# A change to a kernel

A Trainium2 kernel in Tile. Each change is traced through the code before it is run; then its result is given, and at the end why.

## The inputs

From the reference program:

~~~python
D_MODEL = 1024
BATCH = 1
SEQ = 256
DEPTH = 2
D_FF = 2816
FFN_RESIDUAL_SCALE = 0.5
EPS = 1e-6
BLOCK_Q = 128
A_WIDTH = 512
A_CONV = 3
B_WIDTH = 512
B_CONV = 31
C_HEADS = 4
C_QK_DIM = 64
C_V_DIM = 2 * C_QK_DIM
C_QK_WIDTH = C_HEADS * 2 * C_QK_DIM
C_V_WIDTH = C_HEADS * C_V_DIM
D_HEADS = 8
D_HEAD_DIM = 64
D_WIDTH = D_HEADS * D_HEAD_DIM
N_BRANCHES = 4
IN_SPLITS = (A_WIDTH, A_WIDTH, A_WIDTH,
             2 * B_WIDTH,
             C_QK_WIDTH, C_QK_WIDTH, C_V_WIDTH,
             D_WIDTH, D_WIDTH, D_WIDTH, D_HEADS,
             N_BRANCHES * D_MODEL)
IN_WIDTH = sum(IN_SPLITS)
GRID_W = 64
ROPE_THETA = 10000.0
HEAD_DIM = 64
BLOCK = 128
WINDOW = 128
A_HEADS = 6
A_KV_HEADS = 2
B_HEADS = 6
B_KV_HEADS = 2
C_NOPE = 64
C_ROPE = 32
C_V = 64
C_Q_RANK = 192
C_KV_RANK = 128
A_W = A_HEADS * HEAD_DIM
A_KV_W = A_KV_HEADS * HEAD_DIM
B_W = B_HEADS * HEAD_DIM
B_KV_W = B_KV_HEADS * HEAD_DIM
C_W = C_HEADS * C_V
MIX_W = A_W + B_W + C_W
IN_COLS = 2656
def setup_inputs(seed=0):
    out = dict(first_inputs(seed))
    for name, value in second_inputs(seed + 1).items():
        if name != "x":
            out[name + "_2"] = value
    return out
def setup_inputs(seed=0):
    import zlib
    import numpy as np
    out = dict(_drawn_inputs(seed))
    spreads = {}
    factors = {'b_conv_b': 2.764,
     'b_ln_b': 5.746,
     'c_lam_k2': 8.0,
     'norm_g_2': 8.0,
     'a_q_norm_2': 8.0,
     'a_k_norm_2': 8.0,
     'b_sink_2': 8.0,
     'c_q_norm_2': 8.0,
     'c_kv_norm_2': 8.0,
     'final_g_2': 2.676}
    for name, (base, spread) in spreads.items():
        noise = np.random.default_rng([zlib.crc32(name.encode()), seed]).standard_normal(out[name].shape)
        drawn = base * np.exp(spread * noise) if base else spread * noise
        out[name] = __import__('jax').numpy.asarray(drawn.astype(out[name].dtype))
    for name, factor in factors.items():
        out[name] = (out[name] * factor).astype(out[name].dtype)
    return out
~~~

## The kernel

This version passes the check below. Parts that the changes do not touch are left out, as marked.

~~~python
import math
import concourse.bass as bass
import concourse.tile as tile
from concourse import mybir
from concourse._compat import with_exitstack
F32 = mybir.dt.float32
F32R = mybir.dt.float32r
BF16 = mybir.dt.bfloat16
AF = mybir.ActivationFunctionType
ALU = mybir.AluOpType
AX = mybir.AxisListType
PSUM = bass.MemoryType.PSUM
P = 128
DM = 1024
SEQ = 256
NTB = SEQ // P
KD = DM // P
DFF = 2816
DEPTH = 2
EPS = 1e-6
NEG = -1.0e30
BIG = 3.0e38
SUB_COLS = 1024
N_RAW = 4
N_SUB = 8
RATE = 0.8
WINDOW = 4
BRANCHES = ["a", "d", "b", "c"]
GATE_OFF = {"a": 5640, "b": 5640 + DM, "c": 5640 + 2 * DM, "d": 5640 + 3 * DM}
FF_PANELS = [(i * 512, 512) for i in range(DFF // 512)]
FF_LAST = (DFF // 512 * 512, DFF % 512)
MIX_PANELS = {
    "ac": (512, 512), "ax": (1024, 512), "ab": (0, 512), "bg": (2048, 512), "ba": (1536, 512),
    "dv": (5120, 512), "dq": (4096, 512), "dk": (4608, 512), "cq": (2560, 512), "ck": (3072, 512), "cv": (3584, 512),
}
TWO_PANELS = {
    "c1": (2048, 352), "aqk": (0, 512), "avg": (512, 512), "cg": (2400, 256), "bqk": (1024, 512), "bvg": (1536, 512),
}
OUT_ORDER = [6, 7, 0, 1, 2, 3, 4, 5]
class Stream:
    def __init__(self, nc, raw_p, sub_p):
        self.nc, self.raw_p, self.sub_p = nc, raw_p, sub_p
        self.subs = []
        self.first = {}
        self.chunks = {}
        self.raw = {}
        self.pair = {}
        self.next_raw = 0
        self.next_sub = 0
        self.used = 0
        self.free = 0
    def plan(self, key, parts, chunks, order=None):
        n = sum(c for _, c in parts)
        order = order or list(range(chunks))
        ks = 1 if order != sorted(order) else max(1, min(chunks, SUB_COLS // n))
        self.first[key] = (len(self.subs), ks)
        self.chunks[key] = chunks
        for i in range(0, chunks, ks):
            self.subs.append((parts, order[i], min(ks, chunks - i), n))
    def _load(self, j):
        parts, k0, ks, n = self.subs[j]
        t = self.raw_p.tile([P, SUB_COLS], F32, tag="raw", name="raw")
        v = t[:, : ks * n].rearrange("p (k n) -> p k n", n=n)
        c = 0
        for src, m in parts:
            rows = src[k0 * P : (k0 + ks) * P, :]
            self.nc.sync.dma_start(out=v[:, :, c : c + m], in_=rows.rearrange("(k p) n -> p k n", p=P))
            c += m
        self.raw[j] = t
    def load(self, upto):
        while self.next_raw <= min(upto, len(self.subs) - 1):
            self._load(self.next_raw)
            self.next_raw += 1
    def _split(self):
        j = self.next_sub
        self.next_sub += 1
        self.load(j + N_RAW - 1)
        _, _, ks, n = self.subs[j]
        src = self.raw.pop(j)[:, : ks * n]
        hi = self.sub_p.tile([P, SUB_COLS], F32R, tag="whi", name="whi")
        lo = self.sub_p.tile([P, SUB_COLS], F32R, tag="wlo", name="wlo")
        self.nc.scalar.copy(hi[:, : ks * n], src)
        self.nc.vector.tensor_tensor(out=lo[:, : ks * n], in0=src, in1=hi[:, : ks * n].bitcast(F32), op=ALU.subtract)
        self.pair[j] = (hi, lo)
    def ahead(self):
        while self.next_sub < min(self.free + N_SUB, len(self.subs)):
            self._split()
        self.free = self.used
    def get(self, key, k):
        f, ks = self.first[key]
        j = f + k // ks
        while self.next_sub <= j:
            self._split()
        n = self.subs[j][3]
        hi, lo = self.pair[j]
        o = (k % ks) * n
        return hi[:, o : o + n], lo[:, o : o + n]
    def done(self, key, k):
        f, ks = self.first[key]
        j = f + k // ks
        if (k + 1) % ks == 0 or k + 1 == self.chunks[key]:
            assert j == self.used
            self.pair.pop(j)
            self.used = j + 1
@with_exitstack
def encoder_kernel(ctx, tc, I, C, out, upto=None):
    nc = tc.nc
    V, S, G, T = nc.vector, nc.scalar, nc.gpsimd, nc.tensor
    def pool(name, bufs, space=None):
        if space is None:
            return ctx.enter_context(tc.tile_pool(name=name, bufs=bufs))
        return ctx.enter_context(tc.tile_pool(name=name, bufs=bufs, space=space))
    W = Stream(nc, pool("raw", N_RAW), pool("sub", N_SUB))
# ... lines 114 to 128 left out
    def t2(nm, w=512, dt=F32):
        return t2_p.tile([P, w], dt, tag="t2", name=nm)
    def small(nm, w=1):
        return s_p.tile([P, w], F32, tag=nm, name=nm)
    def tb(t):
        return slice(t * P, (t + 1) * P)
    def acc_ps(nm):
        return ps_acc.tile([P, 512], F32, tag="acc", name=nm)
    def mm_ps():
        return ps_mm.tile([P, 512], F32, tag="mm", name="mm")
    nhalf = c_p.tile([P, 8], F32, name="nhalf")
    V.memset(nhalf, -0.5)
    ident = c_p.tile([P, P], F32, name="ident")
    h = [h_p.tile([P, DM], F32, name=f"h{t}") for t in range(NTB)]
    def cols(w, c0, n):
        return (w[:, c0 : c0 + n], n)
    def plan_ffn(l, w):
        g, u, d = I[f"ffn{w}_w_gate"][l], I[f"ffn{w}_w_up"][l], I[f"ffn{w}_w_down"][l]
        for i, (c0, n) in enumerate(FF_PANELS):
            W.plan((l, w, "g", i), [cols(g, c0, n)], KD)
            W.plan((l, w, "u", i), [cols(u, c0, n)], KD)
        W.plan((l, w, "gu"), [cols(g, *FF_LAST), cols(u, *FF_LAST)], KD)
        W.plan((l, w, "d"), [cols(d, 0, DM)], DFF // P)
    for l in range(DEPTH):
        plan_ffn(l, 1)
        for nm, (c0, n) in MIX_PANELS.items():
            W.plan((l, "m", nm), [cols(I["w_in"][l], c0, n)], KD)
        for b in BRANCHES:
            for i in range(2):
                W.plan((l, "m", "g" + b, i), [cols(I["w_in"][l], GATE_OFF[b] + 512 * i, 512)], KD)
                W.plan((l, "m", "o" + b, i), [cols(I[b + "_w_out"][l], 512 * i, 512)], 4)
        W.plan((l, "m", "wo"), [cols(I["w_o"][l], 0, DM)], KD)
        plan_ffn(l, 2)
    for l in range(DEPTH):
        for nm, (c0, n) in TWO_PANELS.items():
            W.plan((l, "s", nm), [cols(I["w_in_2"][l], c0, n)], KD)
        W.plan((l, "s", "wo"), [cols(I["w_out_2"][l], 0, DM)], KD, order=OUT_ORDER)
    clock = [0]
    later = []
    work = []
    filler = []
    purse = [0.0]
    ready = set()
    def defer(fn, d=3):
        later.append((clock[0] + d, fn))
    def step(q, w):
        try:
            cost, d = next(w[2])
            w[0] = clock[0] + d
            return cost
        except StopIteration:
            q.remove(w)
            return 0.0
    def start(name, gens):
        work.extend([0, name, g] for g in gens)
    def slot():
        clock[0] += 1
        W.ahead()
        due = [x for x in later if x[0] <= clock[0]]
        later[:] = [x for x in later if x[0] > clock[0]]
        for _, fn in due:
            fn()
        purse[0] = min(purse[0] + RATE, 2 * RATE)
        for w in list(work[:WINDOW]):
            if purse[0] > 0 and w[0] <= clock[0]:
                purse[0] -= step(work, w)
        while filler and purse[0] > 0:
            purse[0] -= step(filler, filler[0])
    def finish(name):
        for q in (filler, work):
            while True:
                mine = [w for w in q if w[1] == name][:WINDOW]
                if not mine:
                    break
                for w in mine:
                    step(q, w)
    def flush():
        while later:
            later.pop(0)[1]()
    def bcast(src, n, pl, tag):
        t = pl.tile([P, n], F32, tag=tag, name=tag)
        nc.sync.dma_start(out=t, in_=src.partition_broadcast(P))
        return t
    def rpow(ms, w=1, tag="rstd", n=1.0, more=None):
        m = small(tag + "m", w)
        if more is not None:
            V.tensor_scalar(out=m, in0=ms, scalar1=more, scalar2=EPS, op0=ALU.add, op1=ALU.add)
        else:
            V.tensor_scalar(out=m, in0=ms, scalar1=1.0 / n, scalar2=EPS, op0=ALU.mult, op1=ALU.add)
        r = small(tag, w)
        G.tensor_tensor(out=r, in0=m, in1=nhalf[:, :w], op=ALU.pow)
        return r
    def sumsq(src, w, scale=1.0, acc=None):
        j = t2("junk", DM, BF16)
        if acc is None:
            acc = small("ss")
        S.activation(j[:, :w], src, AF.Square, scale=scale, accum_out=acc)
        return acc
    def tr_ps():
        return ps_tr.tile([P, 512], F32, tag="tr", name="tr")
    def tr(p, src, n=4, w=P):
        for i in range(n):
            T.transpose(p[:w, i * P : (i + 1) * P], src[:, i * w : (i + 1) * w], ident)
    def c3(p, n):
        return p[:, : n * P].rearrange("p (c t) -> p c t", t=P)
    def heads(x, nh):
        return x.rearrange("p (h d) -> p h d", h=nh)
    def split_ps(p, hi, lo, scale=None):
        if scale is None:
            S.copy(hi, p)
            V.tensor_tensor(out=lo, in0=p, in1=hi.bitcast(F32), op=ALU.subtract)
        else:
            S.activation(hi, p, AF.Copy if isinstance(scale, float) else AF.Identity, scale=scale)
            V.scalar_tensor_tensor(out=lo, in0=p, scalar=scale, in1=hi.bitcast(F32), op0=ALU.mult, op1=ALU.subtract)
    def pair8(nm):
        return [b8_p.tile([P, KD, SEQ], F32R, tag="b8", name=nm + x) for x in "hl"] + [set()]
    def pair4(nm):
        t = b8_p.tile([P, 2, 4, SEQ], F32R, tag="b8", name=nm)
        return [t[:, 0], t[:, 1], set()]
    def to_T(src, X, t, c0=0, n=4, scale=None):
        p = tr_ps()
        tr(p, src, n)
        split_ps(c3(p, n), X[0][:, c0 : c0 + n, tb(t)], X[1][:, c0 : c0 + n, tb(t)], scale)
        X[2].update((c, t) for c in range(c0, c0 + n))
    def to_T32(src, dst, t):
        p = tr_ps()
        tr(p, src, 4)
        S.copy(dst[:, :, tb(t)], c3(p, 4))
    def start_norm(gvec):
        gB = bcast(gvec, DM, g_p, "g")
        X = pair8("u")
        rs = {}
        def go(t, d):
            x = x4_p.tile([P, DM], F32, tag="x4", name="xg")
            for i in range(2):
                sl = slice(i * 512, (i + 1) * 512)
                V.tensor_tensor(out=x[:, sl], in0=h[t][:, sl], in1=gB[:, sl], op=ALU.mult)
                fn = lambda sl=sl, i=i: to_T(x[:, sl], X, t, c0=4 * i)
                if d:
                    defer(fn, d + i)
                else:
                    fn()
            rs[t] = rpow(sumsq(h[t], DM, scale=1.0 / 32), tag=f"rs{t}")
        return X, rs, go
    def first_norm(gvec):
        g8 = c_p.tile([KD, P], F32, name="g8")
        nc.sync.dma_start(out=g8, in_=gvec.rearrange("(k p) -> k p", p=P))
        nc.sync.dma_start(out=ident, in_=C["ident"])
        gT = c_p.tile([P, KD], F32, name="gT")
        X = pair8("u")
        rs = {}
        def prep():
            p = tr_ps()
            T.transpose(p[:, 0:KD], g8, ident[:KD, :KD])
            V.tensor_copy(gT, p[:, 0:KD])
        def go(t):
            for c0 in (0, 4):
                p = tr_ps()
                tr(p, h[t][:, c0 * P : (c0 + 4) * P])
                for c in range(4):
                    k = c0 + c
                    split_ps(p[:, tb(c)], X[0][:, k, tb(t)], X[1][:, k, tb(t)], gT[:, k : k + 1])
                    X[2].add((k, t))
            rs[t] = rpow(sumsq(h[t], DM, scale=1.0 / 32), tag=f"rs{t}")
        return X, rs, prep, go
    def start_final():
        gB = bcast(I["final_g_2"], DM, g_p, "g")
        def go(t, d):
            x = x4_p.tile([P, DM], F32, tag="x4", name="xf")
            ms = []
            for i in range(2):
                sl = slice(i * 512, (i + 1) * 512)
                V.tensor_tensor(out=x[:, sl], in0=h[t][:, sl], in1=gB[:, sl], op=ALU.mult)
                ms.append(sumsq(h[t][:, sl], 512, scale=1.0 / 32, acc=small(f"ss{i}")))
            r = rpow(ms[0], tag="fin", more=ms[1])
            for i in range(2):
                sl = slice(i * 512, (i + 1) * 512)
                if i == 0:
                    S.activation(x[:, sl], x[:, sl], AF.Identity, scale=r)
                else:
                    V.tensor_scalar(out=x[:, sl], in0=x[:, sl], scalar1=r, scalar2=None, op0=ALU.mult)
                (nc.sync if i == 0 else nc.scalar).dma_start(out=out[0, tb(t), sl], in_=x[:, sl])
        return None, None, go
    def mm3(outs, X, xk, t, key, k, first, last, extra=None):
        wh, wl = W.get(key, k)
        assert (xk, t) in X[2]
        c = 0
        cuts = []
        for o in outs:
            cuts.append((o, wh[:, c : c + o.shape[-1]], wl[:, c : c + o.shape[-1]]))
            c += o.shape[-1]
        if extra:
            cuts.append((extra[0], extra[1][:, xk], extra[2][:, xk]))
        for o, a, b in cuts:
            T.matmul(o, lhsT=X[0][:, xk, tb(t)], rhs=a, start=first, stop=False)
            T.matmul(o, lhsT=X[0][:, xk, tb(t)], rhs=b, start=False, stop=False)
        for o, a, _ in cuts:
            T.matmul(o, lhsT=X[1][:, xk, tb(t)], rhs=a, start=False, stop=last)
        if t == NTB - 1:
            W.done(key, k)
    def block(key, X, n, t, evac, nk=KD, extra=None):
        p = mm_ps()
        if extra:
            p2 = tr_ps()[:, : extra[0].shape[-1]]
        for k in range(nk):
            mm3([p[:, :n]], X, k, t, key, k, k == 0, k == nk - 1, (p2, *extra) if extra else None)
            if k % 2 == 1 and k < nk - 1:
                slot()
        evac(t, (p, p2) if extra else p)
        slot()
    def panels(jobs, X, nk=KD):
        for t in range(NTB):
            for key, n, evac in jobs:
                block(key, X, n, t, evac, nk)
    def panel(key, X, n, evac, nk=KD, extra=None):
        for t in range(NTB):
            block(key, X, n, t, evac, nk, extra)
    def wide(key, XK, nk, tail):
        acc = [[acc_ps("acc") for _ in range(2)] for t in range(NTB)]
        for k in range(nk - tail):
            for t in range(NTB):
                X, xk = XK(k)
                mm3(acc[t], X, xk, t, key, k, k == 0, k == nk - 1)
                slot()
        for t in range(NTB):
            for k in range(nk - tail, nk):
                X, xk = XK(k)
                mm3(acc[t], X, xk, t, key, k, k == 0, k == nk - 1)
                if k < nk - 1:
                    slot()
            yield t, acc[t]
            slot()
    def post(acc, t, gB, scale):
        ms = [sumsq(acc[i], 512, scale=1.0 / 32, acc=small(f"ss{i}")) for i in range(2)]
        r = rpow(ms[0], tag="post", more=ms[1])
        x = x4_p.tile([P, DM], F32, tag="x4", name="xp")
        for i in range(2):
            sl = slice(i * 512, (i + 1) * 512)
            V.scalar_tensor_tensor(out=x[:, sl], in0=acc[i], scalar=r, in1=gB[:, sl], op0=ALU.mult, op1=ALU.mult)
            V.scalar_tensor_tensor(out=h[t][:, sl], in0=x[:, sl], scalar=scale, in1=h[t][:, sl], op0=ALU.mult, op1=ALU.add)
    def sandwich(key, XK, nk, tail, pg, scale, nxt):
        state = nxt()
        for t, acc in wide(key, XK, nk, tail):
            post(acc, t, pg, scale)
            if state:
                state[2](t, 5)
        return state
    def ffn(l, w, U, rs, nxt):
        pg = bcast(I[f"ffn{w}_post_g"][l], DM, g_p, "g")
        H = [pair8("ht") for _ in range(3)]
        jobs = []
        for i, (c0, n) in enumerate(FF_PANELS):
            sg = {}
            def ev_g(t, p, sg=sg):
                sg[t] = t2("sg")
                S.activation(sg[t], p, AF.Silu, scale=rs[t])
            def ev_u(t, p, sg=sg, i=i):
                x = t2("hx")
                V.scalar_tensor_tensor(out=x, in0=p, scalar=rs[t], in1=sg[t], op0=ALU.mult, op1=ALU.mult)
                defer(lambda: to_T(x, H[i // 2], t, c0=4 * (i % 2)))
            jobs += [((l, w, "g", i), n, ev_g), ((l, w, "u", i), n, ev_u)]
        def ev_gu(t, p):
            x = t2("sgu")
            S.activation(x[:, :256], p[:, :256], AF.Silu, scale=rs[t])
            V.scalar_tensor_tensor(out=x[:, 256:], in0=p[:, 256:], scalar=rs[t], in1=x[:, :256], op0=ALU.mult, op1=ALU.mult)
            defer(lambda: to_T(x[:, 256:], H[2], t, c0=4, n=2), 4)
        n0 = 0 if (l, w) == (0, 1) else 2
        panels(jobs[:n0], U)
        for k, n, ev in jobs[n0:]:
            panel(k, U, n, ev)
        panel((l, w, "gu"), U, 512, ev_gu)
        return sandwich((l, w, "d"), lambda k: (H[k // KD], k % KD), DFF // P, 6, pg, 0.5, nxt)
    def mixer(l, U, rs, tab, nxt):
        lam_init = 0.8 - 0.6 * math.exp(-0.3 * l)
        def key(*a):
            return (l, "m") + a
        def scaled(dst, p, t):
            S.activation(dst, p, AF.Identity, scale=rs[t])
        pg = bcast(I["mix_post_g"][l], DM, g_p, "g")
        fb = bcast(I["d_forget_b"][l], 8, l_p, "fb")
        sub_g = l_p.tile([P, 1], F32, tag="subg", name="subg")
        nlam = l_p.tile([P, 1], F32, tag="nlam", name="nlam")
        cw = l_p.tile([P, 4, 37], F32, tag="cw", name="cw")
        hrs = {}
        rows = t2("rows")
        r0 = 0
        for src, n in ((I["b_conv_w"][l], 31), (I["b_conv_b"][l : l + 1], 1), (I["b_ln_g"][l : l + 1], 1), (I["b_ln_b"][l : l + 1], 1), (I["a_conv_w"][l], 3)):
            nc.sync.dma_start(out=rows[r0 : r0 + n, :], in_=src)
            r0 += n
        nc.sync.dma_start(out=sub_g, in_=I["c_subln_g"][l].rearrange("(p o) -> p o", o=1))
        lv = t2("lamv", 256).rearrange("p (i d) -> p i d", i=4)
        for i, nm in enumerate(("q1", "k1", "q2", "k2")):
            nc.sync.dma_start(out=lv[:, i, :], in_=I["c_lam_" + nm][l].partition_broadcast(P))
        def vectors():
            p = tr_ps()
            for c in range(4):
                T.transpose(p[:, c * P : c * P + 37], rows[:37, c * P : (c + 1) * P], ident[:37, :37])
            V.tensor_copy(cw, c3(p, 4)[:, :, 0:37])
            for t in range(NTB):
                hrs[t] = small(f"hrs{t}")
                V.tensor_scalar(out=hrs[t], in0=rs[t], scalar1=0.5, scalar2=None, op0=ALU.mult)
            V.tensor_scalar(out=sub_g, in0=sub_g, scalar1=1.0 - lam_init, scalar2=None, op0=ALU.mult)
            lj = t2("lamj", 64)
            ls2 = small("lams", 2)
            for i in range(2):
                V.tensor_tensor_reduce(lj, lv[:, 2 * i, :], lv[:, 2 * i + 1, :], 1.0, 0.0, ALU.mult, ALU.add, ls2[:, i : i + 1])
            return ls2
        st = {}
        yp = y_p.tile([P, 4, SEQ + 2], F32, tag="y", name="yp")
        G.memset(yp[:, :, 0:2], 0.0)
        def ev_ac(t, p):
            st["ac", t] = t2("ac")
            scaled(st["ac", t], p, t)
        def to_y(x, y, o, t):
            q = tr_ps()
            tr(q, x)
            S.copy(y[:, :, o + t * P : o + (t + 1) * P], c3(q, 4))
        def ev_ax(t, p):
            x = t2("pa")
            V.scalar_tensor_tensor(out=x, in0=p, scalar=rs[t], in1=st.pop(("ac", t)), op0=ALU.mult, op1=ALU.mult)
            defer(lambda: to_y(x, yp, 2, t))
        ca = x4_p.tile([P, 4, SEQ], F32, tag="x4", name="ca")
        def conv_a():
            for c in range(4):
                V.tensor_scalar(out=ca[:, c], in0=yp[:, c, 0:SEQ], scalar1=cw[:, c, 34:35], scalar2=None, op0=ALU.mult)
                for j in (1, 2):
                    V.scalar_tensor_tensor(out=ca[:, c], in0=yp[:, c, j : j + SEQ], scalar=cw[:, c, 34 + j : 35 + j], in1=ca[:, c], op0=ALU.mult, op1=ALU.add)
                yield 0.8, 0
        OT = {}
        def ev_ab(t, p):
            x = t2("ab")
            scaled(x, p, t)
            def fn():
                if t == 0:
                    finish("conv_a")
                    OT["a"] = pair4("at")
                q = tr_ps()
                tr(q, x)
                f = c3(t2("af"), 4)
                V.tensor_tensor(out=f, in0=c3(q, 4), in1=ca[:, :, tb(t)], op=ALU.mult)
                hi, lo = OT["a"][0][:, :, tb(t)], OT["a"][1][:, :, tb(t)]
                S.copy(hi, f)
                V.tensor_tensor(out=lo, in0=f, in1=hi.bitcast(F32), op=ALU.subtract)
                OT["a"][2].update((c, t) for c in range(4))
            defer(fn)
        panels([(key("ac"), 512, ev_ac), (key("ax"), 512, ev_ax)], U)
        ls2 = vectors()
        slot()
        start("conv_a", [conv_a()])
        panel(key("ab"), U, 512, ev_ab)
        slot()
        yb = y_p.tile([P, 4, SEQ + 30], F32, tag="y", name="yb")
        G.memset(yb[:, :, 0:30], 0.0)
        def ev_bg(t, p):
            st["bg", t] = t2("bg")
            S.activation(st["bg", t], p, AF.Sigmoid, scale=rs[t])
        def ev_ba(t, p):
            x = t2("ba")
            V.scalar_tensor_tensor(out=x, in0=p, scalar=rs[t], in1=st.pop(("bg", t)), op0=ALU.mult, op1=ALU.mult)
            defer(lambda: to_y(x, yb, 30, t))
        panel(key("bg"), U, 512, ev_bg)
        panel(key("ba"), U, 512, ev_ba)
        def conv_b():
            cb = x4_p.tile([P, 4, SEQ], F32, tag="x4", name="cb")
            for c in range(4):
                V.tensor_scalar(out=cb[:, c], in0=yb[:, c, 0:SEQ], scalar1=cw[:, c, 0:1], scalar2=cw[:, c, 31:32], op0=ALU.mult, op1=ALU.add)
                for j in range(1, 31):
                    V.scalar_tensor_tensor(out=cb[:, c], in0=yb[:, c, j : j + SEQ], scalar=cw[:, c, j : j + 1], in1=cb[:, c], op0=ALU.mult, op1=ALU.add)
                    yield 0.33, 0
            start("b", [norm_b(cb, t) for t in range(NTB)])
        def norm_b(cb, t):
            p = tr_ps()
            for c in range(4):
                T.transpose(p[:, c * P : (c + 1) * P], cb[:, c, tb(t)], ident)
            bs = small("bst", 6)
            V.bn_stats(out=bs, in_=p)
            mv = small("bmv", 2)
            V.bn_aggr(out=mv, in_=bs)
            r = rpow(mv[:, 1:2], tag="ln")
            x = t2("lnx")
            V.tensor_scalar(out=x, in0=p, scalar1=mv[:, 0:1], scalar2=r, op0=ALU.subtract, op1=ALU.mult)
            yield 1.4, 4
            q = tr_ps()
            tr(q, x)
            v = t2("lnv")
            for c in range(4):
                V.tensor_scalar(out=v[:, tb(c)], in0=q[:, tb(c)], scalar1=cw[:, c, 32:33], scalar2=cw[:, c, 33:34], op0=ALU.mult, op1=ALU.add)
            th = t2("lnt")
            S.activation(th, v, AF.Tanh, scale=0.5)
            if "b" not in OT:
                OT["b"] = pair4("bt")
            yield 0.8, 1
            V.scalar_tensor_tensor(out=v, in0=th, scalar=1.0, in1=v, op0=ALU.add, op1=ALU.mult)
            split_ps(c3(v, 4), OT["b"][0][:, :, tb(t)], OT["b"][1][:, :, tb(t)], 0.5)
            OT["b"][2].update((c, t) for c in range(4))
            yield 1.2, 1
        dcv = b8_p.tile([P, 2, NTB, 512], F32, tag="b8", name="dcv")
        dqk = b8_p.tile([P, 2, 4, SEQ], F32, tag="b8", name="dqk")
        T8 = b8_p.tile([P, 8, SEQ], F32, tag="b8", name="T8")
        diag = tab["mask"].unsqueeze(1).to_broadcast([P, 8, P])
        z8 = {}
        wf32 = l_p.tile([P, KD, 8], F32, tag="wf32", name="wf32")
        nc.sync.dma_start(out=wf32, in_=I["w_in"][l][:, 5632:5640].rearrange("(k p) n -> p k n", p=P))
        wf = l_p.tile([P, 2, KD, 8], F32R, tag="wf", name="wf")
        S.copy(wf[:, 0], wf32)
        V.tensor_tensor(out=wf[:, 1], in0=wf32, in1=wf[:, 0].bitcast(F32), op=ALU.subtract)
        def ev_dv(t, pp):
# ... lines 536 to 542 left out
            if t == 1:
# ... lines 544 to 546 left out
                V.tensor_scalar(out=nlam, in0=nlam, scalar1=-lam_init, scalar2=None, op0=ALU.add)
                for i in range(NTB):
                    S.activation(z8[i][1], z8[i][1], AF.Exp, scale=-1.0)
                for i in range(NTB):
                    z, lg = z8[i]
                    S.activation(lg, lg, AF.Ln, bias=1.0)
                    V.scalar_tensor_tensor(out=z, in0=z, scalar=0.0, in1=lg, op0=ALU.min, op1=ALU.subtract)
                defer(cums, 6)
        def cums():
            pc = tr_ps()
            T.matmul(pc[:8, 0:SEQ], lhsT=z8[0][0], rhs=tab["tri"], start=True, stop=False)
            T.matmul(pc[:8, P:SEQ], lhsT=z8[1][0], rhs=tab["tri"][:, 0:P], start=False, stop=True)
            c8 = t2("c8")
            S.activation(c8[:8, 0:SEQ], pc[:8, 0:SEQ], AF.Copy, scale=-8.0)
            scr = dram_p.tile([8, SEQ], F32, tag="scr", name="scr")
            nc.gpsimd.dma_start(out=scr, in_=c8[:8, 0:SEQ])
            nc.gpsimd.dma_start(out=T8, in_=scr.rearrange("h t -> (h t)").partition_broadcast(P).rearrange("p (h t) -> p h t", h=8))
            G.tensor_tensor(out=T8[:, :, P:SEQ], in0=T8[:, :, P:SEQ], in1=diag, op=ALU.add)
            defer(lambda: have.update(("T8", t) for t in range(NTB)), 6)
        have = set()
        def ev_T(dst, nm):
            def ev(t, p):
                x = t2("qk")
                scaled(x, p, t)
                def fn():
                    to_T32(x, dst, t)
                    have.add((nm, t))
                defer(fn)
            return ev
        def wait(*names):
            while not {(n, t) for n in names for t in range(NTB)} <= have:
                yield 0.0, 1
        panel(key("dv"), U, 512, ev_dv, extra=(wf[:, 0], wf[:, 1]))
        filler.append([0, "b", conv_b()])
        panel(key("dq"), U, 512, ev_T(dqk[:, 0], "dq"))
        panel(key("dk"), U, 512, ev_T(dqk[:, 1], "dk"))
        def logits(qk, pairs, qb, nk):
            L = [heads(acc_ps("L"), 2) for _ in range(2)]
            for j, c in enumerate(pairs):
                for i in range(2):
                    pr = slice(64 * i, 64 * i + 64)
                    T.matmul(L[i][:, j, :nk], lhsT=qk[pr, 0, c, tb(qb)], rhs=qk[pr, 1, c, 0:nk], start=True, stop=True)
            return L
        def soft(L, bias, e, nm, sm):
            V.tensor_tensor_reduce(e, L, bias, -0.125, BIG, ALU.add, ALU.min, nm)
            S.activation(e, e, AF.Exp, scale=-1.0, bias=nm, accum_out=sm)
        def attn_d(qb, cg, sh):
            yield from wait("dq", "dk", "T8")
            yield 0.0, 1
            nb = qb + 1
            nk = P * nb
            if cg == 0:
                if qb == 0:
                    G.tensor_tensor(out=T8[:, :, 0:P], in0=T8[:, :, 0:P], in1=diag, op=ALU.add)
                sh["sm"] = small(f"dsm{qb}", 8)
            sm = sh["sm"]
            L = logits(dqk, (cg, cg + 1), qb, nk)
            nm = small("dnm", 4)
            es = [heads(t2("de"), 2) for _ in range(2)]
            for j in range(2):
                for i in range(2):
                    hh = 2 * (cg + j) + i
                    soft(L[i][:, j, :nk], T8[:, hh, :nk], es[j][:, i, :nk], nm[:, 2 * j + i : 2 * j + i + 1], sm[:, hh : hh + 1])
            yield 0.7 * nb, 3
            eTs = []
            for j in range(2):
                pt = tr_ps()
                for i in range(2):
                    for kb in range(nb):
                        T.transpose(pt[:, tb(i * nb + kb)], es[j][:, i, tb(kb)], ident)
                eT = t2("det")
                S.copy(eT[:, : 2 * nk], pt[:, : 2 * nk])
                eTs.append(eT)
                yield 0.0, 1
            yield 0.0, 1
            if cg == 0:
                sh["o"] = acc_ps("do")
            o = sh["o"]
            for j in range(2):
                for i in range(2):
                    hh = 2 * (cg + j) + i
                    v = slice(hh * 64, (hh + 1) * 64)
                    for kb in range(nb):
                        T.matmul(o[:, v], lhsT=eTs[j][:, tb(i * nb + kb)], rhs=dcv[:, 0, kb, v], start=kb == 0, stop=kb == nb - 1)
            if cg == 0:
                return
            r = small("drs", 8)
            V.reciprocal(out=r, in_=sm)
            x = t2("dx")
            V.tensor_tensor(out=heads(x, 8), in0=heads(o, 8), in1=r.unsqueeze(2).to_broadcast([P, 8, 64]), op=ALU.mult)
            yield 0.7, 2
            if "d" not in OT:
                OT["d"] = pair4("dt")
            to_T(x, OT["d"], qb)
            yield 0.6, 1
        for qb in (1, 0):
            sh = {}
            start("d", [attn_d(qb, cg, sh) for cg in (0, 2)])
        cqk = b8_p.tile([P, 2, 4, SEQ], F32, tag="b8", name="cqk")
        panel(key("cq"), U, 512, ev_T(cqk[:, 0], "cq"))
        panel(key("ck"), U, 512, ev_T(cqk[:, 1], "ck"))
        def attn_c(qb, h0, sh):
            yield from wait("cq", "ck")
            yield 0.0, 1
            nb = qb + 1
            nk = P * nb
            L = logits(cqk, (h0, h0 + 1), qb, nk)
# ... lines 654 to 656 left out
            for j in range(2):
                for i in range(2):
                    n = slice(2 * j + i, 2 * j + i + 1)
                    soft(L[i][:, j, :nk], tab["alibi"][:, h0 + j, SEQ - nk :], es[j][:, i, :nk], nm[:, n], sm[:, n])
            yield 0.7 * nb, 1
            r = small("crs", 4)
            V.reciprocal(out=r, in_=sm)
            V.tensor_scalar(out=r[:, 1:4:2], in0=r[:, 1:4:2], scalar1=nlam, scalar2=None, op0=ALU.mult)
            for j in range(2):
                e = es[j]
                V.tensor_scalar(out=e[:, 0, :nk], in0=e[:, 0, :nk], scalar1=r[:, 2 * j : 2 * j + 1], scalar2=None, op0=ALU.mult)
                V.scalar_tensor_tensor(out=e[:, 0, :nk], in0=e[:, 1, :nk], scalar=r[:, 2 * j + 1 : 2 * j + 2], in1=e[:, 0, :nk], op0=ALU.mult, op1=ALU.add)
            yield 0.3 + 0.54 * nb, 2
            pt = tr_ps()
            for j in range(2):
# ... lines 672 to 674 left out
            S.copy(eT[:, : 2 * nk], pt[:, : 2 * nk])
            yield from wait("cv")
            yield 0.0, 2
            if h0 == 0:
                sh["o", qb] = acc_ps("co")
            o = sh["o", qb]
            for j in range(2):
                hs = tb(h0 + j)
                for kb in range(nb):
                    T.matmul(o[:, hs], lhsT=eT[:, tb(j * nb + kb)], rhs=dcv[:, 1, kb, hs], start=kb == 0, stop=kb == nb - 1)
            if h0 == 0:
                return
# ... lines 687 to 691 left out
            V.tensor_tensor(out=c3(x, 4), in0=c3(o, 4), in1=r.unsqueeze(2).to_broadcast([P, 4, P]), op=ALU.mult)
            yield 0.7, 3
            if "c" not in OT:
                OT["c"] = pair4("ct")
            to_T(x, OT["c"], qb, scale=sub_g)
            yield 0.6, 1
        sh_c = {}
        start("c", [attn_c(qb, h0, sh_c) for qb in range(2) for h0 in (0, 2)])
        def ev_cv(t, p):
            scaled(dcv[:, 1, t, :], p, t)
            have.add(("cv", t))
        panel(key("cv"), U, 512, ev_cv)
        M = None
        MT = None
        for b in BRANCHES:
            for i in range(2):
                sl = slice(512 * i, 512 * (i + 1))
                gt = {}
                def ev_gate(t, p):
                    gt[t] = t2("gate")
                    S.activation(gt[t], p, AF.Tanh, scale=hrs[t])
                def ev_out(t, p):
                    m = M[:, t, sl]
                    if b == BRANCHES[0]:
                        V.scalar_tensor_tensor(out=m, in0=gt[t], scalar=1.0, in1=p, op0=ALU.add, op1=ALU.mult)
                    else:
                        V.scalar_tensor_tensor(out=gt[t], in0=gt[t], scalar=1.0, in1=p, op0=ALU.add, op1=ALU.mult)
                        (V if b == BRANCHES[-1] else G).tensor_tensor(out=m, in0=m, in1=gt[t], op=ALU.add)
                    if b == BRANCHES[-1]:
                        defer(lambda m=m, i=i: to_T(m, MT, t, c0=4 * i, scale=0.5), 3)
                panel(key("g" + b, i), U, 512, ev_gate)
                if i == 0:
                    finish(b)
                if b == BRANCHES[0] and i == 0:
                    M = b8_p.tile([P, NTB, DM], F32, tag="b8", name="merged")
                if b == BRANCHES[-1] and i == 0:
                    MT = pair8("mt")
                panel(key("o" + b, i), OT[b], 512, ev_out, nk=4)
        return sandwich(key("wo"), lambda k: (MT, k), KD, 6, pg, 1.0, nxt)
    def second(l, U, rs, tab, nxt):
        def key(*a):
            return (l, "s") + a
        def scaled(dst, p, t):
            S.activation(dst, p, AF.Identity, scale=rs[t])
        lt = g_p.tile([P, DM], F32, tag="g", name="ltab")
        cg = lt[:, 0:256].rearrange("p (t i d) -> p t i d", t=NTB, i=2)
        sg = lt[:, 256:512].rearrange("p (t i d) -> p t i d", t=NTB, i=2)
        gqk = lt[:, 512:640].rearrange("p (i d) -> p i d", i=2)
        gc = lt[:, 640:960]
# ... lines 741 to 744 left out
        sk = l_p.tile([P, 6], F32, tag="sk", name="sk")
        nsk = l_p.tile([P, 6], F32, tag="nsk", name="nsk")
        nc.sync.dma_start(out=sk, in_=I["b_sink_2"][l].partition_broadcast(P))
        wu = y_p.tile([P, 1280], F32, tag="y", name="wu")
# ... lines 749 to 751 left out
        G.tensor_scalar(out=nsk, in0=sk, scalar1=-1.0, scalar2=None, op0=ALU.mult)
        for t in range(NTB):
            for i in range(2):
                G.tensor_tensor(out=cg[:, t, i], in0=tab["ax_cos"][:, t], in1=gqk[:, i], op=ALU.mult)
                gv = gqk[:, i].rearrange("p (g s w) -> p g s w", g=2, s=2)
                tv = tab["ax_sin"][:, t].rearrange("p (g s w) -> p g s w", g=2, s=2)
# ... lines 758 to 778 left out
        qk_s = [b8_p.tile([P, 8, SEQ], F32R, tag="b8", name="qks") for _ in range(2)]
        k_lo = [t2_p.tile([P, 2, SEQ], F32R, tag="t2", name="klo") for _ in range(2)]
        c_T = b8_p.tile([P, 2, 4, SEQ], F32, tag="b8", name="cT")
        vv = v_p.tile([P, NTB, 512], F32, tag="vv", name="vv")
        gg = b8_p.tile([P, NTB, DM], F32, tag="b8", name="gg")
        have = set()
        def ev_c1(t, p):
# ... lines 786 to 793 left out
            def up():
                q = tr_ps()
                T.transpose(q[:, 0:P], n[:, 0:P], ident)
                T.transpose(q[:64, P : 2 * P], n[:, P:192], ident)
                T.transpose(q[:, 2 * P : 3 * P], n[:, 192:320], ident)
                nT = t2("nT")
                V.tensor_copy(nT[:64, 0 : 3 * P], q[:64, 0 : 3 * P])
                V.tensor_copy(nT[64:P, 0:P], q[64:P, 0:P])
                V.tensor_copy(nT[64:P, 2 * P : 3 * P], q[64:P, 2 * P : 3 * P])
                defer(lambda: up2(nT), 3)
            def up2(nT):
                qp, kp = acc_ps("qp"), acc_ps("kp")
# ... lines 806 to 814 left out
                rope(kt[:, :, 64:96], heads(z[:, 320:352], 1), tab["ml_cos"][:, t], tab["ml_sin"][:, t], 1, 1)
                defer(lambda: fin(qt, kt), 5)
            def fin(qt, kt):
                for i, x in enumerate((qt, kt)):
                    q = tr_ps()
                    for hh in range(4):
                        T.transpose(q[:96, tb(hh)], x[:, hh, :], ident)
                    S.copy(c_T[:96, i, :, tb(t)], c3(q, 4)[:96])
                have.add(("c", t))
            defer(up, 6)
        def stack(p, qs, kl, t):
            A, B = slice(0, 64), slice(64, P)
            for g, (r, o) in enumerate(((A, B), (B, A))):
                S.copy(qs[r, 4 * g : 4 * g + 4, tb(t)], p[r])
                S.copy(qs[o, 4 * g + 3, tb(t)], p[r, 3])
                hi = qs[r, 4 * g : 4 * g + 4, tb(t)].bitcast(F32)
                V.tensor_tensor(out=qs[o, 4 * g : 4 * g + 3, tb(t)], in0=p[r, 0:3], in1=hi[:, 0:3], op=ALU.subtract)
                for x in (r, o):
                    V.tensor_tensor(out=kl[x, g, tb(t)], in0=p[r, 3], in1=hi[:, 3], op=ALU.subtract)
        def ev_qk(i):
            def ev(t, p):
                z = t2("zq")
                scaled(z, p, t)
                if i == 0:
# ... lines 839 to 843 left out
                    V.tensor_tensor(out=heads(z, 8), in0=heads(z, 8), in1=r.unsqueeze(2).to_broadcast([P, 8, 64]), op=ALU.mult)
                    tq, tk = (cg[:, t, 0], sg[:, t, 0]), (cg[:, t, 1], sg[:, t, 1])
                else:
                    tq = tk = (tab["r1_cos"][:, t], tab["r1_sin"][:, t])
# ... lines 848 to 851 left out
                def fin():
                    p = tr_ps()
                    tr(p, d, 4)
                    stack(c3(p, 4), qk_s[i], k_lo[i], t)
                    have.add(("ab"[i], t))
                defer(fin, 8 if i == 0 else 6)
            return ev
        def gate(t, p, o, n):
            th = t2("th")
            S.activation(th[:, :n], p, AF.Tanh, scale=hrs[t])
            V.scalar_tensor_tensor(out=gg[:, t, o : o + n], in0=th[:, :n], scalar=1.0, in1=p, op0=ALU.add, op1=ALU.mult)
        def ev_vg(i):
            def ev(t, p):
                scaled(vv[:, t, P * i : P * (i + 1)], p[:, 0:P], t)
                gate(t, p[:, P:512], 384 * i, 384)
                have.add(("ab"[i] + "v", t))
            return ev
        def ev_cg(t, p):
            gate(t, p[:, :256], 768, 256)
            have.add(("cv", t))
        O = []
        def attn(nm_, qb, banks, nh, sh, qk, scale, c0, vsl, mask=None, sink=False):
            while not {(nm_, 0), (nm_, 1)} <= have:
                yield 0.0, 1
            yield 0.0, 1
            if "sm" not in sh:
                sh["sm"] = small(nm_ + "sm", nh)
                sh["nm"] = small(nm_ + "nm", nh)
            sm, nm = sh["sm"], sh["nm"]
            L = [heads(acc_ps("L"), 2) for _ in banks]
            es = [heads(t2("e"), 2) for _ in banks]
            for i in range(len(banks[0])):
                for b in range(len(banks)):
                    q, ks = qk(banks[b][i])
                    for n, k in enumerate(ks):
                        T.matmul(L[b][:, i], lhsT=q[:, tb(qb)], rhs=k, start=n == 0, stop=n == len(ks) - 1)
            for b, hh in enumerate(banks):
                hs = slice(hh[0], hh[-1] + 1)
                if mask is None:
                    V.tensor_reduce(out=nm[:, hs], in_=L[b][:, : len(hh)], axis=AX.X, op=ALU.max, negate=True)
                    V.tensor_scalar(out=nm[:, hs], in0=nm[:, hs], scalar1=scale, scalar2=None, op0=ALU.mult)
                for i, x in enumerate(hh):
                    if mask is not None:
                        V.tensor_tensor_reduce(es[b][:, i], L[b][:, i], mask[:, qb], -scale, BIG, ALU.add, ALU.min, nm[:, x : x + 1])
                if sink:
                    V.tensor_tensor(out=nm[:, hs], in0=nm[:, hs], in1=nsk[:, hs], op=ALU.min)
                for i, x in enumerate(hh):
                    src, sc = (L[b][:, i], scale) if mask is None else (es[b][:, i], -1.0)
                    S.activation(es[b][:, i], src, AF.Exp, scale=sc, bias=nm[:, x : x + 1], accum_out=sm[:, x : x + 1])
            yield 0.7 * len(banks), 3
            eTs = []
            for b, hh in enumerate(banks):
# ... lines 904 to 909 left out
                V.tensor_copy(eT[:, : 2 * n * P], pt[:, : 2 * n * P])
                eTs.append(eT)
                yield 0.6, 1
            yield 0.0, 1
            while not {(nm_ + "v", 0), (nm_ + "v", 1)} <= have:
                yield 0.0, 1
            if "o" not in sh:
                sh["o"] = acc_ps("o")
# ... lines 918 to 936 left out
            V.tensor_tensor(out=heads(x[:, :n], nh), in0=heads(o[:, :n], nh), in1=r.unsqueeze(2).to_broadcast([P, nh, 64]), op=ALU.mult)
            V.scalar_tensor_tensor(out=x[:, :n], in0=x[:, :n], scalar=hrs[qb], in1=gg[:, qb, c0 * P : c0 * P + n], op0=ALU.mult, op1=ALU.mult)
            yield 1.2, 3
            if not O:
                O.extend(pair8("o"))
            to_T(x, O, qb, c0=c0, n=n // P)
            yield 0.6, 1
        def ab_qk(i):
            def qk(hh):
                g, j = divmod(hh, 3)
                return qk_s[i][:, 4 * g + j, :], (qk_s[i][:, 4 * g + 3, :], k_lo[i][:, g, :])
            return qk
        SIX = ([[0, 1]], [[2, 3]], [[4, 5]])
        def branch(nm_, groups, *a, **k):
            nh = sum(len(b) for g in groups for b in g)
            for qb in range(2):
                sh = {}
                start(nm_, [attn(nm_, qb, g, nh, sh, *a, **k) for g in groups])
        panels([(key("c1"), 352, ev_c1), (key("aqk"), 512, ev_qk(0))], U)
        branch("c", ([[0, 1]], [[2, 3]]), lambda hh: (c_T[:96, 0, hh, :], (c_T[:96, 1, hh, :],)), 96.0**-0.5, 6, lambda hh: 256 + 64 * hh)
        branch("a", SIX, ab_qk(0), 0.125, 0, lambda hh: 64 * (hh // 3))
        panel(key("avg"), U, 512, ev_vg(0))
        panel(key("cg"), U, 256, ev_cg)
        panel(key("bqk"), U, 512, ev_qk(1))
        branch("b", SIX, ab_qk(1), 0.125, 3, lambda hh: P + 64 * (hh // 3), mask=tab["win"], sink=True)
        panel(key("bvg"), U, 512, ev_vg(1))
        finish("c")
# ... lines 964 to 966 left out
        def outs(t, n0, n1):
            if n0 == 0:
                accs[t] = [mm_ps() if t == 0 else acc_ps("acc") for _ in range(2)]
            for n in range(n0, n1):
                mm3(accs[t], O, OUT_ORDER[n], t, key("wo"), n, n == 0, n == KD - 1)
                slot()
        for t in range(NTB):
            outs(t, 0, 5)
        finish("b")
        for t in range(NTB):
            if l == DEPTH - 1 and t == NTB - 1:
                for i in range(2):
                    for n in range(5, KD):
                        wh, wl = W.get(key("wo"), n)
                        k, sl = OUT_ORDER[n], slice(512 * i, 512 * (i + 1))
                        assert (k, t) in O[2]
                        T.matmul(accs[t][i], lhsT=O[0][:, k, tb(t)], rhs=wh[:, sl], start=False, stop=False)
                        T.matmul(accs[t][i], lhsT=O[0][:, k, tb(t)], rhs=wl[:, sl], start=False, stop=False)
                        T.matmul(accs[t][i], lhsT=O[1][:, k, tb(t)], rhs=wh[:, sl], start=False, stop=n == KD - 1)
                for n in range(5, KD):
                    W.done(key("wo"), n)
            else:
                outs(t, 5, KD)
            for i in range(2):
                sl = slice(512 * i, 512 * (i + 1))
                V.tensor_tensor(out=h[t][:, sl], in0=h[t][:, sl], in1=accs[t][i], op=ALU.add)
            if state:
                state[2](t, 3)
        return state
    def store():
        for t in range(NTB):
            nc.sync.dma_start(out=out[0, tb(t), :], in_=h[t])
    def tables(names, nm):
        ct = ct_p.tile([P, 1408], F32, tag="ctab", name=nm)
        o = 0
        for t_, k, n in names:
            tab[t_] = ct[:, o : o + k * n]
            nc.sync.dma_start(out=tab[t_], in_=C[t_])
            if k > 1:
                tab[t_] = tab[t_].rearrange("p (k n) -> p k n", k=k)
            o += k * n
    tab = {}
    def norm_of(nm, l):
        return lambda: start_norm(I[nm][l])
    stages = []
    for l in range(DEPTH):
# ... lines 1013 to 1056 left out
    def rope(pos, dim):
        inv = f(10000.0) ** (-np.arange(0, dim, 2, dtype=f) / f(dim))
        ang = pos.astype(f)[:, None] * inv[None, :].astype(f)
        c, s = np.cos(ang.astype(f)), np.sin(ang.astype(f))
        return np.concatenate([c, c], 1).astype(f), np.concatenate([-s, s], 1).astype(f)
    def lay(a):
        return np.ascontiguousarray(a.reshape(NTB, P, -1).transpose(1, 0, 2).reshape(P, -1)).astype(f)
# ... lines 1064 to 1073 left out
def kernel(**inputs):
# ... lines 1075 to 1081 left out
    def dram(name, a):
        a = _np.ascontiguousarray(a)
        arrays[name] = a
        return nc.dram_tensor(name, a.shape, _mybir.dt.from_np(a.dtype), kind="ExternalInput").ap()
# ... lines 1086 to 1088 left out
    out = nc.dram_tensor("out_0_dram", shape, _mybir.dt.from_np(_np.dtype("float32")), kind="ExternalOutput").ap()
# ... lines 1090 to 1094 left out
~~~

## The check

Each version is built for the chip and then run in the instruction-level simulator with its race detector on. The run must end, and the outputs must be finite and agree with the reference within bounds. A version can fail by a data race, a semaphore race, a deadlock, NaN or inf, wrong values, a read of memory that it has not written, or a refusal by the build. The simulator fills memory that was never written with NaN and refuses most reads of bytes that still belong to an earlier tile. Tile gives a tile its slot at its first write; tiles of one tag take their slots in the order in which the code first writes them, while other ready work may be reordered; a deadlock over slots is found when the kernel is built. The race detector takes semaphore waits and drains, with what follows from them, as order. Queue order serves between TensorE's matmuls and transposes, except in the row-tile case below; on another engine it does not order a compute instruction's write after an earlier compute instruction's read, whatever the distance. It also counts as data races, when nothing orders them, two engines on one PSUM bank and 32-partition quadrant, reads included; two matmuls from different row tiles of one tiling mode into one bank and quadrant; and two Pool instructions in which different Q7 cores both read or both write the same 16 partitions, the cores being counted from each operand's start partition. A wait on an engine's compute instruction covers its earlier compute instructions. Most reads of SBUF or PSUM bytes last written under another tensor's name are refused, padding included.

## Change 1, to the kernel above

~~~diff
--- before.py
+++ after.py
@@ -24,7 +24,7 @@
 N_RAW = 4
 N_SUB = 8
 RATE = 0.8
-WINDOW = 4
+WINDOW = 8
 BRANCHES = ["a", "d", "b", "c"]
 GATE_OFF = {"a": 5640, "b": 5640 + DM, "c": 5640 + 2 * DM, "d": 5640 + 3 * DM}
 FF_PANELS = [(i * 512, 512) for i in range(DFF // 512)]
@@ -169,7 +169,7 @@
     filler = []
     purse = [0.0]
     ready = set()
-    def defer(fn, d=3):
+    def defer(fn, d=4):
         later.append((clock[0] + d, fn))
     def step(q, w):
         try:
@@ -263,7 +263,9 @@
             for i in range(2):
                 sl = slice(i * 512, (i + 1) * 512)
                 V.tensor_tensor(out=x[:, sl], in0=h[t][:, sl], in1=gB[:, sl], op=ALU.mult)
-                fn = lambda sl=sl, i=i: to_T(x[:, sl], X, t, c0=4 * i)
+                def fn(sl=sl, i=i):
+                    with tc.high_priority():
+                        to_T(x[:, sl], X, t, c0=4 * i)
                 if d:
                     defer(fn, d + i)
                 else:
@@ -434,6 +436,7 @@
                 V.tensor_tensor_reduce(lj, lv[:, 2 * i, :], lv[:, 2 * i + 1, :], 1.0, 0.0, ALU.mult, ALU.add, ls2[:, i : i + 1])
             return ls2
         st = {}
+        filled = []
         yp = y_p.tile([P, 4, SEQ + 2], F32, tag="y", name="yp")
         G.memset(yp[:, :, 0:2], 0.0)
         def ev_ac(t, p):
@@ -443,12 +446,15 @@
             q = tr_ps()
             tr(q, x)
             S.copy(y[:, :, o + t * P : o + (t + 1) * P], c3(q, 4))
+            filled.append(o)
         def ev_ax(t, p):
             x = t2("pa")
             V.scalar_tensor_tensor(out=x, in0=p, scalar=rs[t], in1=st.pop(("ac", t)), op0=ALU.mult, op1=ALU.mult)
             defer(lambda: to_y(x, yp, 2, t))
         ca = x4_p.tile([P, 4, SEQ], F32, tag="x4", name="ca")
         def conv_a():
+            while filled.count(2) < NTB:
+                yield 0.0, 1
             for c in range(4):
                 V.tensor_scalar(out=ca[:, c], in0=yp[:, c, 0:SEQ], scalar1=cw[:, c, 34:35], scalar2=None, op0=ALU.mult)
                 for j in (1, 2):
@@ -489,6 +495,7 @@
         panel(key("bg"), U, 512, ev_bg)
         panel(key("ba"), U, 512, ev_ba)
         def conv_b():
+            assert filled.count(30) == NTB
             cb = x4_p.tile([P, 4, SEQ], F32, tag="x4", name="cb")
             for c in range(4):
                 V.tensor_scalar(out=cb[:, c], in0=yb[:, c, 0:SEQ], scalar1=cw[:, c, 0:1], scalar2=cw[:, c, 31:32], op0=ALU.mult, op1=ALU.add)
@@ -596,8 +603,6 @@
             nb = qb + 1
             nk = P * nb
             if cg == 0:
-                if qb == 0:
-                    G.tensor_tensor(out=T8[:, :, 0:P], in0=T8[:, :, 0:P], in1=diag, op=ALU.add)
                 sh["sm"] = small(f"dsm{qb}", 8)
             sm = sh["sm"]
             L = logits(dqk, (cg, cg + 1), qb, nk)
@@ -607,6 +612,9 @@
                 for i in range(2):
                     hh = 2 * (cg + j) + i
                     soft(L[i][:, j, :nk], T8[:, hh, :nk], es[j][:, i, :nk], nm[:, 2 * j + i : 2 * j + i + 1], sm[:, hh : hh + 1])
+            if qb == 1:
+                hs = slice(2 * cg, 2 * cg + 4)
+                G.tensor_tensor(out=T8[:, hs, 0:P], in0=T8[:, hs, 0:P], in1=diag[:, 0:4], op=ALU.add)
             yield 0.7 * nb, 3
             eTs = []
             for j in range(2):
~~~

### Trace

**1. The hunks.**
- `WINDOW = 8`: up to eight generators step per slot and per `finish` round. This touches tags acc, tr and t2.
- `defer(fn, d=4)`: default-deferred work runs one slot later (`to_T`, `to_y`, `ev_T`, `ev_ab`).
- `start_norm`: the deferred `to_T` runs under `tc.high_priority()`. This touches tr and X (b8).
- `filled`: a Python list appended in `to_y`; `conv_a` polls it and `conv_b` asserts on it.
- `attn_d`: the Pool add of `diag` to `T8[:, :, 0:P]` moves from before the qb=0 logits to after the qb=1 softmax, four heads at a time.

**2. Does `conv_a` spin for ever?** `finish` steps generators and never runs `later`, so a poll inside it could loop endlessly. Let `ev_ax` for t=1 run at clock c. Its `to_y` is due at c+4. The slot after evac gives c+1, and the slot after `vectors()` gives c+2. `panel(key("ab"))` spends three slots on k=1,3,5, so `to_y` runs at c+4 and `ev_ab` t=0 runs at c+5. Its `fn`, which calls `finish("conv_a")`, is due at c+9. By then `filled.count(2)` is 2. Without the poll, `conv_a` would first step at c+3, one slot before the last `to_y`; the line `while filled.count(2) < NTB` covers exactly that.

**3. The assert in `conv_b`.** The generator body begins at its first step, after `filler.append`, which follows the whole dv panel. `ev_ba` t=1 at c gives `to_y` at c+4, inside dv's t=0 block. The count of 30 is then 2, and `filled` is fresh in each `mixer` call.

**4. Other consumers of the later defer.** A block with nk=8 has slots at k=1,3,5 and one after evac. Work deferred at c is due at c+4, the k=5 slot of the next block, before that block's evac. So no `hx` or `qk` tile outlives the next evac. In `ev_u`, `H` is read only after the remaining panels and `gu`; `mm3` also asserts `(xk, t) in X[2]`. For the last u panel, the gu panel adds eight slots.

**5. Is the T8 mask added at the right time?** With cg=0, `hh = 2 * (cg + j) + i` covers heads 0..3 and `hs` is 0:4; with cg=2, both are 4..7. The qb=1 reads of columns 0:256 come first, then the add to columns 0:128, then qb=0 must read. Generators start as (qb1,cg0), (qb1,cg2), (qb0,cg0), (qb0,cg2), called A, B, C, D. All wait on the same names and take the same `yield 0.0, 1`.

With the dv t=1 evac as clock 0, T8 is marked at 12 and dk t=1 at 20. At slot 20 all four pass. At 21, A takes 1.4 and the purse goes negative; B, C and D wait. The loop scans in list order, so whenever C has purse, A already had it at the same clock, and B likewise stands before D. `finish` also steps in list order. Thus the add for a head group is always written before its qb=0 reader. Tile derives the VectorE/Pool dependencies on T8.

Operands: `diag[:, 0:4]` is [P,4,P], matching `T8[:, hs, 0:P]`, F32 in SBUF, start partition 0. Pool touches no PSUM, which the Trainium skill's page on PSUM forbids it. The upper half P:SEQ still gets its diag in `cums`. Each group is masked once.

**6. PSUM banks under the wider window.** `wide` holds four acc tiles, `outs` holds two mm tiles, and the dv block holds one tr tile while deferred work takes another. With eight banks per partition, as the Trainium skill's page on PSUM gives, that fixes acc at 4.

Question: can `o` tiles and L tiles exceed four? In the mixer, d runs from slot 21; A returns near 27 and D ends near 34. `ck` t=1 is marked at 36, so c starts after d's `o` tiles are gone. Within one name, the last qb group steps at or before the other qb's first, in the same list order. It takes its `o` matmuls and evacuation in the same step, so one `o` per name is live. Two L plus one `o` is three.

**7. The same in `second`.** Now c (four) and a (first four) overlap. Let clock 0 follow aqk t=1. Name a is ready at 7, c at 9, "cv" after slot 15. `qp` and `kp` of t=1 come at 4, before any a logits at 8. After that: one `o` for c, one for a, one for b, and one L, which is four at most. `accs[1]` takes two more, but after `finish("c")`, and chunks 0..2 from a must be in O by then or `mm3` asserts. With b's single `o` and one L that is four again. Lines 964 to 966 and 918 to 936 are left out, so the finish of a and the early return are not visible.

**8. t2 under the wider window.** An `e` tile is freed only after an `eT` from the same tag is written, so many live `e` tiles could stall. Purse is 1.6 at slot 8: a's groups 0,1,2 take softmax (purse -0.5); slot 9: group 3; slots 10, 11, 12: c's first three. Slot 13: c's first writes `eT`, then c's fourth takes softmax. Held then: four a `e`, three c `e`, and one `k_lo` (the second is first written by bqk at 25), with one slot needed for the next `eT`: nine.

`eT`, `th` and `x` free themselves without a further t2 tile, so they only delay. The mixer's attention holds two `e` tiles per generator for four generators, up to eight with its `eT`, in the passing code. The bufs count stands in lines 114 to 128, left out. This stays open: deadlock if t2 has eight or fewer slots.

**9. High priority.** The hoisted transposes read `x`, written earlier, and `ident`; their tr and b8 tiles are still first written in code order. The defaults `sl=sl, i=i` bind correctly; `x` and `t` belong to one `go` call, and `X` to one `start_norm` call. Priority drops no dependency, so no stale read follows.

**10. `finish("b")` in `second`.** bqk t=1 is marked at 29 and bvg at 31; `finish("b")` comes after ten more slots, so no poll spins there. The mixer's `finish(b)` calls come well after cv at 40.

**11. Weighing.** Python order, mask order and PSUM banks close. The one unclosed risk is t2 occupancy with eight generators open, which would be a slot deadlock at build. The riskiest new access is the moved T8 add, closed by `for qb in (1, 0)` with the in-order scan of `work[:WINDOW]`. The forecast is a pass, with deadlock as the alternative.

Verdict before the run: it passes the check (chance of passing: 64 in 100).

### Result

The version passed the check.

## Why change 1 passed

A near version read memory that it had not written, or went out of bounds:

~~~text
RuntimeError: Attempt to read data for sbuf tensor yp_1678 (id: 308) accessed memory that's partially uninitialized
~~~

From that version to this one:

~~~diff
--- before.py
+++ after.py
@@ -437,4 +437,5 @@
             return ls2
         st = {}
+        filled = []
         yp = y_p.tile([P, 4, SEQ + 2], F32, tag="y", name="yp")
         G.memset(yp[:, :, 0:2], 0.0)
@@ -446,4 +447,5 @@
             tr(q, x)
             S.copy(y[:, :, o + t * P : o + (t + 1) * P], c3(q, 4))
+            filled.append(o)
         def ev_ax(t, p):
             x = t2("pa")
@@ -452,4 +454,6 @@
         ca = x4_p.tile([P, 4, SEQ], F32, tag="x4", name="ca")
         def conv_a():
+            while filled.count(2) < NTB:
+                yield 0.0, 1
             for c in range(4):
                 V.tensor_scalar(out=ca[:, c], in0=yp[:, c, 0:SEQ], scalar1=cw[:, c, 34:35], scalar2=None, op0=ALU.mult)
@@ -492,4 +496,5 @@
         panel(key("ba"), U, 512, ev_ba)
         def conv_b():
+            assert filled.count(30) == NTB
             cb = x4_p.tile([P, 4, SEQ], F32, tag="x4", name="cb")
             for c in range(4):
@@ -599,6 +604,4 @@
             nk = P * nb
             if cg == 0:
-                if qb == 0:
-                    G.tensor_tensor(out=T8[:, :, 0:P], in0=T8[:, :, 0:P], in1=diag, op=ALU.add)
                 sh["sm"] = small(f"dsm{qb}", 8)
             sm = sh["sm"]
@@ -610,4 +613,7 @@
                     hh = 2 * (cg + j) + i
                     soft(L[i][:, j, :nk], T8[:, hh, :nk], es[j][:, i, :nk], nm[:, 2 * j + i : 2 * j + i + 1], sm[:, hh : hh + 1])
+            if qb == 1:
+                hs = slice(2 * cg, 2 * cg + 4)
+                G.tensor_tensor(out=T8[:, hs, 0:P], in0=T8[:, hs, 0:P], in1=diag[:, 0:4], op=ALU.add)
             yield 0.7 * nb, 3
             eTs = []
~~~

The change delays each default `defer` by a slot, so the last `to_y` into `yp` comes due four slots after the `ev_ax` evacuation of t=1. `start("conv_a", [conv_a()])` stands only two slots after that evacuation, so the generator's first step falls in the next slot, the third. `slot()` runs due work before generators, so at a delay of three the same slot wrote `yp` first; at four it does not.

Without the poll, `conv_a` emits reads of `yp[:, c, 0:SEQ]` while the columns from 2 + P on are not written in code order. Tile derives dependencies from the accesses it has seen, so nothing can order those reads behind a later write. The near version, which lacks the poll, was refused on `yp_1678` as "partially uninitialized"; the tensor name fits this read, and the exact instruction is likely the first tap of `conv_a`.

`while filled.count(2) < NTB` keeps the generator back until both `to_y` calls have run. `finish("conv_a")`, which never runs `later`, is itself deferred from the later `ev_ab`, so the poll is already met there.

The two versions also differ in the T8 mask lines; the message does not mention T8. The moved add is sound: each group of four heads is masked after its qb=1 softmax and before its qb=0 one.

On a chip. No chip run of this version is shown, and a pass in the simulator leaves that open.

The trace in hindsight. The forecast was right. Step 2 decided it: it placed the unpolled first step "one slot before the last `to_y`", which the near version's message bears out. Step 5 closes the moved T8 add by list order.

Step 8 is false in "An `e` tile is freed only after an `eT` from the same tag is written": in `attn_d` the last reads of `es[j]` are the transposes into `pt`, and `eT` is first written from `pt` after them, so an `e` slot can free before any `eT` takes one. (In `second` the transposes are in the left-out lines, but its `eT` is likewise copied from `pt`.) The mixer's "up to eight with its `eT`" is loosely put: four generators with two `e` tiles each are already eight, and each `eT` takes the place of an `e`. Its purse arithmetic uses costs partly from printed yields and leaves the t2 count open; the pass settles that no slot deadlock arises in this build. Step 7 rested on left-out lines for `o`; the pass settles that doubt for the build too.

Step 11 names the T8 add as riskiest, though the `yp` read was the one that broke nearby.

To carry over. When a change alters the delay of deferred writes in a slot-scheduled kernel, count the slot of each deferred write against the first step of every generator that reads the buffer, and look for a poll or flag that ties them.
